# A change to a kernel

A Trainium2 kernel in raw Bass. Each change is traced through the code before it is run; then its result is given, and at the end why.

## The inputs

From the reference program:

~~~python
D_MODEL = 1024
BATCH = 1
SEQ = 1024
DEPTH = 2
A_HEADS = 4
A_QK_DIM = 64
A_V_DIM = 2 * A_QK_DIM
A_QK_COLS = A_HEADS * 2 * A_QK_DIM
A_WIDTH = A_HEADS * A_V_DIM
ROPE_THETA = 500000.0
ROPE_DIM = A_QK_DIM // 4
Q_BLOCK = 128
NEG_INF = -1e30
C_WIDTH = 512
CONV_WIDTH = 3
R_HEADS = 4
R_QK_DIM = 64
R_V_DIM = 2 * R_QK_DIM
R_QK_COLS = R_HEADS * R_QK_DIM
R_WIDTH = R_HEADS * R_V_DIM
R_CHUNK = 128
RET_THETA = 10000.0
N_BRANCH = 3
BRANCH_WIDTH = 512
EPS = 1e-6
SPLIT_SIZES = (A_QK_COLS, A_QK_COLS, A_WIDTH, A_WIDTH,
               C_WIDTH, C_WIDTH, C_WIDTH, C_WIDTH,
               R_QK_COLS, R_QK_COLS, R_WIDTH, R_WIDTH,
               N_BRANCH * D_MODEL)
IN_COLS = sum(SPLIT_SIZES)
D_MIX = D_MODEL
CONV_WIDTH_2 = D_MIX // 4
CONV_GROUPS = 4
CONV_K = 31
MLA_HEADS = 8
MLA_NOPE = 64
MLA_ROPE = 32
MLA_QK = MLA_NOPE + MLA_ROPE
MLA_V = 64
MLA_WIDTH = MLA_HEADS * MLA_V
Q_LORA = 768
KV_LORA = 256
ROPE_THETA_2 = 10000.0
SG_HEADS = 4
SG_CHUNK = 128
def setup_inputs(seed=0):
    out = dict(first_inputs(seed))
    for name, value in second_inputs(seed + 1).items():
        if name != "x":
            out[name + "_2"] = value
    return out
def setup_inputs(seed=0):
    import zlib
    import numpy as np
    out = dict(_drawn_inputs(seed))
    spreads = {}
    factors = {'attn_subln_g': 8.0,
     'final_norm_g': 3.452,
     'conv_b_2': 4.823,
     'conv_ln_g_2': 35.232,
     'conv_ln_b_2': 64.0,
     'conv_pw_b_2': 45.36,
     'q_norm_g_2': 4.593,
     'qk_q_g_2': 5.279,
     'qk_k_g_2': 4.459,
     'sg_ln_g_2': 64.0,
     'sg_ln_b_2': 200.0,
     'sg_b_2': 6.468,
     'branch_norm_g_2': 5.282}
    for name, (base, spread) in spreads.items():
        noise = np.random.default_rng([zlib.crc32(name.encode()), seed]).standard_normal(out[name].shape)
        drawn = base * np.exp(spread * noise) if base else spread * noise
        out[name] = __import__('jax').numpy.asarray(drawn.astype(out[name].dtype))
    for name, factor in factors.items():
        out[name] = (out[name] * factor).astype(out[name].dtype)
    return out
~~~

## The kernel

This version passes the check below. Parts that the changes do not touch are left out, as marked.

~~~python
from contextlib import ExitStack
import math
import numpy as np
import concourse.bass as bass
from concourse import mybir
F32 = mybir.dt.float32
F32R = mybir.dt.float32r
BF16 = mybir.dt.bfloat16
ALU = mybir.AluOpType
ACT = mybir.ActivationFunctionType
AX_X = mybir.AxisListType.X
class Group:
    pass
P = 128
SEQ, D_MODEL, DEPTH = 1024, 1024, 2
KT = D_MODEL // P
NT = SEQ // P
HALF = SEQ // 2
# ... lines 19 to 21 left out
A_QK = 64
# ... lines 23 to 30 left out
B1_SLOTS = [([("vt", 0, 0)], [("q", 1, 0), ("x0", 0, 0, True)]),
            ([("vt", 0, 1)], [("q", 1, 1), ("x0", 0, 1, True)]),
# ... lines 33 to 39 left out
B2_PRELUDE = [("q", 0, 0, 0), ("kv", 0, 0, 0), ("q", 0, 1, 0), ("st", 0, 0, 0), ("ks", 0, 0, 0), ("vt", 0, 0, 0),
              ("kv", 0, 1, 0), ("st", 0, 1, 0), ("q", 0, 0, 1), ("ks", 0, 1, 0), ("vt", 0, 1, 0), ("kv", 0, 0, 1),
              ("st", 0, 0, 1)]
B2_STEPS = [([], [("ks", 0, 0, 1)]),
            ([("q", 0, 1, 1)], []),
            ([("st", 0, 1, 1)], [("vt", 0, 0, 1)]),
            ([("kv", 0, 1, 1)], [("ks", 0, 1, 1)]),
            ([("vt", 0, 1, 1)], [("q", 1, 0, 0)]),
            ([("st", 1, 0, 0)], [("kv", 1, 0, 0)]),
            ([("ks", 1, 0, 0)], []),
            ([("vt", 1, 0, 0)], []),
            ([], []),
            ([("q", 1, 1, 0)], []),
            ([("st", 1, 1, 0)], []),
            ([], [("kv", 1, 1, 0)]),
            ([("ks", 1, 1, 0)], []),
            ([("vt", 1, 1, 0)], []),
# ... lines 57 to 62 stand in the diff
O_AT = ((6, 1), (7, 0), (7, 1), (8, 1), (9, 0), (9, 1), (10, 1), (11, 0), (11, 1), (12, 1), (13, 0), (13, 1), (14, 0),
        (14, 1), (15, 0), (15, 1))
O_STEPS = {at: (O_ORDER[n // 2], n % 2) for n, at in enumerate(O_AT)}
def pair_pieces(p, i, behind):
    out = [(kind, p + dp, sd, half) for kind, dp, sd, half in B2_STEPS[i][behind] if p + dp < PAIRS]
# ... lines 68 to 72 left out
def all_pair_pieces():
    out = list(B2_PRELUDE)
# ... lines 75 to 93 left out
    for kind, h, half in all_pieces(B1_PRELUDE, B1_SLOTS, HEADS):
# ... lines 95 to 125 left out
    for kind, p, sd, half in all_pair_pieces():
# ... lines 127 to 182 left out
class Ring:
    def __init__(self, name, uses, sem, buffers=2):
# ... lines 185 to 187 left out
        self.filled_sem = sem(f"{name}_filled")
# ... lines 189 to 191 left out
    def filled(self, L, use, j=0):
        return self.filled_sem, L * self.n + self.at[use] + 1 + 2 * j
    def drained(self, L, use, j=0):
# ... lines 195 to 198 left out
    def room(self, L, use, j=0):
# ... lines 200 to 207 left out
    def __init__(self, sem, per_layer, before=0):
        self.sem, self.per, self.before = sem, per_layer, before
    def upto(self, L, k):
        return self.sem, L * self.per + k + self.before
class Chain:
    def __init__(self, sem, base=0):
        self.sem, self.k = sem, base
# ... lines 215 to 220 left out
PAN2 = {p[0]: i for i, p in enumerate(P2)}
# ... lines 222 to 256 left out
def build(nc, x, w1, par1, lamv, finalg, w2, par2, pww, sgw, sgb, consts, ropes, ng, out, xs):
    with ExitStack() as top:
        def sem(name):
            return top.enter_context(nc.semaphore(name))
        def sb(name, shape, dt=F32):
            return top.enter_context(nc.sbuf_tensor(name, shape, dt))
        X = sb("X", [P, KT, SEQ])
        Hhi = sb("Hhi", [P, KT, SEQ], F32R)
        Hlo = sb("Hlo", [P, KT, SEQ], F32R)
        stage = sb("stage", [P, 2, KT * P])
        Whi = sb("Whi", [P, 2, KT * P], F32R)
        Wlo = sb("Wlo", [P, 2, KT * P], F32R)
# ... lines 269 to 277 left out
        psA = top.enter_context(nc.psum_tensor("psA", [P, 2, SEQ], F32))
        psT = top.enter_context(nc.psum_tensor("psT", [P, 2, SEQ], F32))
        env = Group()
        env.nc, env.x, env.par1, env.lamv, env.finalg, env.ng = nc, x, par1, lamv, finalg, ng
        env.par2, env.pww, env.sgw, env.sgb, env.consts = par2, pww, sgw, sgb, consts
        env.ropes, env.out, env.xs, env.X, env.Hhi, env.Hlo = ropes, out, xs, X, Hhi, Hlo
        env.Whi, env.Wlo, env.ident, env.ones, env.identb = Whi, Wlo, ident, ones, identb
        env.maskb, env.rope, env.epsc, env.psA, env.psT, env.sem, env.gg = maskb, rope, epsc, psA, psT, sem, gg
        s = env.s = Group()
        s.credit, s.w_split, s.w_hi, s.panel_begun = credit, sem("w_split"), sem("w_hi"), sem("panel_begun")
        s.w_loaded = [sem("w_loaded0"), sem("w_loaded1")]
        env.out_filled, env.x_ready = Tally(sem("out_filled"), 2 * KT), Tally(sem("x_ready"), 2 * KT)
        env.saved = [Tally(sem(f"saved{half}"), 16) for half in (0, 1)]
        env.sq_done, env.sq_added = Tally(sem("sq_done"), 2 * KT), Tally(sem("sq_added"), 2 * (KT - 1))
        env.summed, env.rstd = Tally(sem("summed"), 2), Tally(sem("rstd"), 2)
        env.h_scaled, env.h_hi, env.h_lo = (Tally(sem(n), 2 * KT) for n in ("h_scaled", "h_hi", "h_lo"))
        env.par2_in = sem("par2_in")
# ... lines 295 to 312 left out
        def _(pool):
            pool.memset(credit[:, 0:1], 0.0).then_inc(s.w_split, 2)
            pool.memset(credit[:, 1:2], 0.0).then_inc(s.panel_begun, 1)
            pool.wait_ge(s.w_split, 2)
            for w_dram, panels, the_runs, base in parts:
                NP = len(panels)
                with pool.Fori(0, DEPTH) as L:
                    for p0, pairs, sizes, off in the_runs:
                        with pool.Fori(0, pairs) as i:
                            for b in (0, 1):
                                n = sizes[b]
                                pool.wait_ge(s.w_loaded[b], (L * (NP // 2) + p0 // 2 + 1 + base // 2 + i) * 16)
                                pool.wait_ge(s.panel_begun, L * NP + p0 + b + 1 + base + i * 2)
# ... lines 326 to 344 left out
def three_pass_half(pe, dst, whi, wlo, rhi, rlo, nk, M, half, begun, arrived=None):
    c = slice(half * HALF, (half + 1) * HALF)
    for k in range(nk):
        if arrived is not None:
            arrived(k)
        cols = slice(k * M, (k + 1) * M)
        for w, r, end in ((whi, rhi, False), (whi, rlo, False), (wlo, rhi, True)):
            mm = pe.matmul(dst[0:M], w[:, cols], r[k][:, c], start=k == 0 and w is whi and r is rhi,
                           stop=k == nk - 1 and end)
            if begun is not None:
                mm.then_inc(begun, 1)
                begun = None
    return mm
# ... lines 358 to 364 left out
        cols = slice(k * M, (k + 1) * M)
# ... lines 366 to 381 left out
def cols(half):
    return slice(half * HALF, (half + 1) * HALF)
def squares_added(n):
    return n if n < KT else n - 1
def first_block(env):
    nc, X, Hhi, Hlo, rope, ident, ones = env.nc, env.X, env.Hhi, env.Hlo, env.rope, env.ident, env.ones
    psA, psT, identb, maskb, epsc = env.psA, env.psT, env.identb, env.maskb, env.epsc
    SCALE = A_QK ** -0.5
    with ExitStack() as ctx:
        def sem(name):
            return env.sem("b1_" + name)
        def sb(name, shape, dt=F32):
            return ctx.enter_context(nc.sbuf_tensor("b1_" + name, shape, dt))
# ... lines 395 to 398 left out
        rraw = sb("rraw", [P, 2, SEQ])
        par = sb("par", [P, DEPTH, C1.n])
        cur = sb("cur", [P, C1.n])
        fing = sb("fing", [P, KT])
# ... lines 403 to 413 left out
        A = Ring("b1A", a_uses, env.sem)
# ... lines 415 to 424 left out
        out_filled, x_ready, sq_done, sq_added = env.out_filled, env.x_ready, env.sq_done, env.sq_added
        summed, rstd, h_scaled, h_hi, h_lo = env.summed, env.rstd, env.h_scaled, env.h_hi, env.h_lo
# ... lines 427 to 433 left out
        sq2_done, sq2_added, summed2, mean2, root2, both, x_fin = (
            sem(n) for n in ("sq2_done", "sq2_added", "summed2", "mean2", "root2", "both", "x_fin"))
# ... lines 436 to 450 left out
        CX, CB = ([HELD.get((n, c), wk[:, t]) for c in range(B1_TILES)] for n, t in (("cx", 4), ("cb", 5)))
# ... lines 452 to 454 left out
        PR = [[X[:, 4], X[:, 5]], [X[:, 6], X[:, 7]]]
        TMP, ROT = upad[:, 2:2 + HALF], upad[:, 2 + HALF:]
        XT = [first[:, 0], first[:, 1]] + [wk[:, t] for t in range(2, NT)]
        Y, JUNK = [rtab[:, 0:D_MODEL], rraw[:, 0]], psT[:, 1]
# ... lines 459 to 465 stand in the diff
                return psT[:, 0, cols(t % 2)]
            return psA[:, t % 2, HALF:]
        Q, KK, V = wk[:, 0], wk[:, 1], wk[:, 2]
        RSQ, R_ROT, R_RAWV = upad[:, 2:], rraw[:, 0], rraw[:, 1]
# ... lines 470 to 485 left out
        def head_rows(h):
            return slice((h % 2) * A_QK, (h % 2 + 1) * A_QK)
        def ring_of(use):
            return (A, psA) if use in A.at else (T, psT)
# ... lines 490 to 492 left out
                sp.dma_start(XT[t], x_tiles[t]).then_inc(x_in[t], 16)
            for k, dst in ((K.ones, ones[:]), (K.mask, MASK)):
                sp.dma_start(dst, env.consts[:, k:k + P]).then_inc(consts_in, 16)
        env.r_rot, env.x_fin = r_rot, x_fin
# ... lines 497 to 503 stand in the diff
                pe.wait_ge(*h_scaled.upto(DEPTH - 1, KT))
            pe.matmul(ROOT2, ones[:], SQSUM2[:, cols(half)], start=True, stop=True).then_inc(summed2, 1)
        def sums(pe, L, half):
            pe.wait_ge(*sq_added.upto(L - 1, (KT - 1) * (half + 1)))
            if half:
                pe.wait_ge(*h_scaled.upto(L - 1, KT))
            pe.matmul(RSTD, ones[:], SQSUM[:, cols(half)], start=True, stop=True).then_inc(summed.sem, 1)
        env.last_sums = last_sums
        def tensor(pe):
            def panel(L, name, rhi, rlo, nk=KT, j=0, arrived=None):
# ... lines 514 to 517 left out
                three_pass(pe, psA[:, A.buf(name)], env.Whi[:, p % 2], env.Wlo[:, p % 2],
                           [rhi[:, k] for k in range(nk)], [rlo[:, k] for k in range(nk)], nk, P, s.panel_begun)\
                    .then_inc(A.filled_sem, 1)
            def half_panel(L, name, half):
# ... lines 522 to 525 left out
                mm = three_pass_half(pe, psA[:, A.buf(name), cols(half)], env.Whi[:, p % 2], env.Wlo[:, p % 2],
                                     [Hhi[:, k] for k in range(KT)], [Hlo[:, k] for k in range(KT)], KT, P, half,
                                     s.panel_begun if half else None)
                if half:
                    mm.then_inc(A.filled_sem, 1)
            def full(dst, lhsT, rhs, start=True, stop=True):
                for h in (0, 1):
                    c = slice(h * HALF, (h + 1) * HALF)
# ... lines 534 to 539 left out
            def scores(L, h, q):
                n = (q + 1) * P
                for c in (0, 1):
                    use = ("s", h, q, c)
                    if A.before(use):
                        pe.wait_ge(*A.room(L, use))
                if q == 0:
                    pe.wait_ge(*rotated.upto(L, 4 * h + 4))
                for k0 in range(0, n, HALF):
                    k1 = min(n, k0 + HALF)
                    for c in (0, 1):
                        dst, rows = psA[:, A.buf(("s", h, q, c))], slice(c * A_QK, (c + 1) * A_QK)
                        pe.matmul(dst[:, k0:k1], AQ[h % 2][rows, q * P:n], AK[h % 2][rows, k0:k1], start=True,
                                  stop=k1 < n)
                for c in (0, 1):
                    dst = psA[:, A.buf(("s", h, q, c))]
                    pe.matmul(dst[:, q * P:n], identb[:], maskb[:], start=False, stop=True)\
                        .then_inc(A.filled_sem, 1)
            def piece(L, use):
# ... lines 559 to 565 left out
                c, psF = slice(half * HALF, (half + 1) * HALF), bank(use)
# ... lines 567 to 569 left out
                if kind == "vt":
# ... lines 571 to 575 left out
                if kind in ("q", "k", "v", "z") or kind in EARLY:
                    mm = three_pass_half(pe, psF, env.Whi[:, p % 2], env.Wlo[:, p % 2],
                                         [Hhi[:, k] for k in range(KT)], [Hlo[:, k] for k in range(KT)], KT, P,
                                         half, s.panel_begun if half == (kind == "k" and h == 0) else None,
                                         arrived if kind == "q" and h == 0 else None)
                elif kind == "vt":
# ... lines 582 to 585 left out
                mm.then_inc(F.filled_sem, 1)
            def values(L, h, g):
# ... lines 588 to 595 left out
                mm.then_inc(AV.filled_sem, 1)
            def attention(L):
# ... lines 598 to 610 left out
                for h in range(HEADS):
                    for q in range(NT):
# ... lines 613 to 623 left out
                        for use in turns(h, q):
                            k0 = 4 * use[-1]
                            pe.wait_ge(*F.room(L, use))
                            turn(bank(use), PR[q % 2][0][:, k0 * P:], min(4, q + 1 - k0)).then_inc(F.filled_sem, 1)
# ... lines 628 to 637 left out
            def turn_keys(L, pr):
# ... lines 639 to 641 left out
                turn(psT[:, T.buf(use)], KZ, NT).then_inc(T.filled_sem, 1)
            def turn_values(L, h):
# ... lines 644 to 646 left out
                turn(psT[:, T.buf(use)], R_RAWV, NT).then_inc(T.filled_sem, 1)
            def chunk_scores(L, h):
# ... lines 649 to 655 left out
                mm.then_inc(ring.filled_sem, 1)
            def chunk_states(L, h):
                use, rows = ("kv", h), head_rows(h)
                pe.wait_ge(*T.drained(L, ("rvt", h)))
                if h % 2 == 0:
                    pe.wait_ge(*T.drained(L, ("ks", h // 2)))
# ... lines 662 to 666 left out
                mm.then_inc(T.filled_sem, 1)
            def chunk_outputs(L, h):
# ... lines 669 to 680 left out
                mm.then_inc(ring.filled_sem, 1)
            def head_squares(L, h):
# ... lines 683 to 685 left out
                full(psT[:, T.buf(use)], ones[:], RSQ).then_inc(T.filled_sem, 1)
            def turn_normed(tiles):
                for t in tiles:
# ... lines 689 to 691 left out
                    turn(psA[:, t % 2], Y[t % 2], KT).then_inc(y_turned, 1)
            def turn_tokens(half):
                for t in range(4 * half, 4 * half + 4):
# ... lines 695 to 698 left out
                    turn(psA[:, t % 2], XT[t], KT).then_inc(x_turned, 1)
            pe.wait_ge(consts_in, 48)
            turn_normed(range(4))
            for L in range(DEPTH):
# ... lines 703 to 750 left out
                for n, (half, j) in enumerate(OUTS):
# ... lines 752 to 756 left out
                    if n >= 2:
                        pe.wait_ge(*x_ready.upto(L, n - 1))
                    else:
                        pe.wait_ge(*A.drained(L, ("branch", 2, KT - 2 + n)))
                    three_pass_half(pe, OUT[n % 2], env.Whi[:, p % 2], env.Wlo[:, p % 2],
                                    [Hhi[:, k] for k in range(KT)], [Hlo[:, k] for k in range(KT)], KT, P, half,
                                    s.panel_begun, None if j else arrived).then_inc(out_filled.sem, 1)
# ... lines 764 to 768 left out
        def scalar(act):
            def root(L, use, dst, mean, done, cols=SEQ):
# ... lines 771 to 774 left out
                act.activation(dst, dst, ACT.Exp, scale=-0.5).then_inc(done, 1)
            def take(L, use, dst, func=ACT.Copy, j=0):
                act.wait_ge(*A.filled(L, use, j))
                act.activation(dst, psA[:, A.buf(use)], func).then_inc(A.freed(use), 1)
# ... lines 779 to 786 left out
            def piece(L, use):
# ... lines 788 to 801 left out
                elif kind == "ss":
                    n = 2 * h + half
                    act.wait_ge(*F.filled(L, use))
                    act.activation(TMP, psF, ACT.Ln, bias=epsc[:, 0:1], scale=1.0 / P).then_inc(F.freed(use), 1)
                    act.wait_ge(*F.drained(L, use))
                    act.activation(TMP, TMP, ACT.Exp, scale=-0.5).then_inc(a_rs.sem, 1)
# ... lines 808 to 816 left out
            def attention(L):
# ... lines 818 to 840 left out
                act.activation(lam[:, 2:4], lam[:, 0:2], ACT.Exp).then_inc(lam_exp.sem, 1)
# ... lines 842 to 844 left out
                if L == 0:
                    act.dma_start(rtab[:], env.consts[:, K.dmask:K.n]).then_inc(rtab_in, 16)
                    act.dma_start(fing[:], env.finalg).then_inc(rtab_in, 16)
# ... lines 848 to 880 left out
            def gates(L, i):
                with act.Fori(0, KT // 2) as jj:
                    for b in (0, 1):
# ... lines 884 to 886 left out
                        act.activation(wk[:, GATES[i] + b], psA[:, A.buf(use)], ACT.Sigmoid)\
                            .then_inc(A.freed(use), 1)
            def keys(L, pr):
                act.wait_ge(*T.filled(L, ("ks", pr)))
                act.activation(KS, psT[:, T.buf(("ks", pr))], ACT.Copy).then_inc(T.freed(("ks", pr)), 1)
# ... lines 892 to 902 left out
            def normed_tokens(t):
                act.wait_ge(x_in[t], 16)
                tok_step.step(act, act.activation(JUNK, XT[t], ACT.Square, accum_out=tok[:, 0, t:t + 1]))
                tok_step.step(act, act.activation(tok[:, 0, t:t + 1], tok[:, 0, t:t + 1], ACT.Ln, bias=epsc[:, 0:1],
                                                  scale=1.0 / D_MODEL))
                act.activation(tok[:, 1, t:t + 1], tok[:, 0, t:t + 1], ACT.Exp, scale=-0.5).then_inc(tok_rs, 1)
            def high_tokens(t):
                act.wait_ge(y_turned, t + 1)
                act.activation(Hhi[:, :, t * P:(t + 1) * P], by_chunk(psA[:, t % 2]), ACT.Copy).then_inc(h_hi.sem, 2)
            def copy_tokens(half):
                for t in range(4 * half, 4 * half + 4):
                    act.wait_ge(x_turned, t + 1)
                    act.activation(X[:, :, t * P:(t + 1) * P], by_chunk(psA[:, t % 2]), ACT.Copy).then_inc(x_copied, 1)
                act.wait_ge(x_copied, 4 * half + 4)
                act.dma_start(xs_v[:, :, cols(half)], X[:, :, cols(half)]).then_inc(saved[half].sem, 16)
            def norm_root(L, half):
                act.wait_ge(*summed.upto(L - 1, half + 1))
# ... lines 920 to 926 stand in the diff
                act.activation(MEAN2, MEAN2, ACT.Exp, scale=-0.5).then_inc(root2, 1)
            def high(L, half, t):
                act.wait_ge(*h_scaled.upto(L - 1, half * KT + t + 1))
                act.activation(Hhi[:, t, cols(half)], scaled_tile(L, half, t), ACT.Copy).then_inc(h_hi.sem, 1)
# ... lines 931 to 946 left out
            for L in range(DEPTH):
# ... lines 948 to 991 left out
                for n, (half, j) in enumerate(OUTS):
# ... lines 993 to 997 left out
                    act.wait_ge(*x_ready.upto(L, n + 1))
# ... lines 999 to 1020 left out
            act.wait_ge(x_fin, KT)
            act.dma_start(xs_v[:, :, cols(0)], X[:, :, cols(0)]).then_inc(saved[0].sem, 16)
        def vector(dve):
# ... lines 1024 to 1218 left out
            def low_tokens(t):
                c = slice(t * P, (t + 1) * P)
                dve.wait_ge(*h_hi.upto(0, 2 * t + 2))
                dve.tensor_tensor(Hlo[:, :, c], by_chunk(psA[:, t % 2]), Hhi[:, :, c].bitcast(F32), ALU.subtract)\
                    .then_inc(h_lo.sem, 2)
            def scaled(L, half, t):
                if half * KT + t >= 2:
                    dve.wait_ge(*h_lo.upto(L, half * KT + t - 1))
                if t == 0:
                    dve.wait_ge(*((both, half + 1) if L == DEPTH else rstd.upto(L - 1, half + 1)))
                gain, root = (env.gg, MEAN2) if L == DEPTH else (cur[:, C1.norm:C1.norm + KT], RSTD)
                dve.scalar_tensor_tensor(out=scaled_tile(L, half, t), in0=X[:, t, cols(half)], scalar=gain[:, t:t + 1],
                                         in1=root, op0=ALU.mult, op1=ALU.mult).then_inc(h_scaled.sem, 1)
            def low(L, half, t):
                dve.wait_ge(*h_hi.upto(L, half * KT + t + 1))
                dve.tensor_tensor(Hlo[:, t, cols(half)], scaled_tile(L, half, t), Hhi[:, t, cols(half)].bitcast(F32), ALU.subtract)\
# ... lines 1235 to 1240 left out
                    if t == KT - 1:
                        low(L, half, t)
            def means(half):
                dve.wait_ge(*rstd.upto(DEPTH - 1, half + 1))
# ... lines 1245 to 1257 stand in the diff
                c = cols(half)
                if j == 0:
                    return
                if j > 1:
# ... lines 1262 to 1286 left out
            for L in range(DEPTH):
# ... lines 1288 to 1297 left out
                for c in range(B1_TILES):
                    dve.wait_ge(*A.filled(L, ("cc", c)))
                    conv_taken(("cx", c))
                    dve.tensor_tensor(upad[:, 2:], psA[:, A.buf(("cc", c))], CX[c], ALU.mult)\
# ... lines 1302 to 1343 left out
                for n, (half, j) in enumerate(OUTS):
# ... lines 1345 to 1349 left out
                    dve.tensor_tensor(X[:, j, c], OUT[n % 2], BACK[n % KT], ALU.add).then_inc(x_ready.sem, 1)
                    if n:
                        add_out_square(L, n - 1)
                    if n == KT:
                        if L + 1 < DEPTH:
                            layer_params(L + 1)
                        else:
                            dve.wait_ge(env.par2_in, 32)
                            step(dve.tensor_tensor(env.gg[:], fing[:], env.norm2, ALU.mult))
                    if n == KT + 2 and L + 1 == DEPTH:
# ... lines 1360 to 1372 stand in the diff
        def last_finished(dve):
            for j in range(KT):
                dve.scalar_tensor_tensor(out=X[:, j, cols(1)], in0=X[:, j, cols(1)], scalar=fing[:, j:j + 1], in1=RSTD,
                                         op0=ALU.mult, op1=ALU.mult).then_inc(x_fin, 1)
        env.last_finished = last_finished
        return load_inputs, tensor, scalar, vector
def second_block(env):
    nc, X, Hhi, Hlo, rope, ident, ones = env.nc, env.X, env.Hhi, env.Hlo, env.rope, env.ident, env.ones
    psA, psT, identb, maskb, epsc = env.psA, env.psT, env.identb, env.maskb, env.epsc
    SCALE = M_QK ** -0.5
    with ExitStack() as ctx:
        def sem(name):
            return env.sem("b2_" + name)
        def sb(name, shape, dt=F32):
            return ctx.enter_context(nc.sbuf_tensor("b2_" + name, shape, dt))
# ... lines 1388 to 1404 left out
        A = Ring("b2A", a_uses, env.sem)
# ... lines 1406 to 1416 left out
        out_filled, x_ready, sq_done, sq_added = env.out_filled, env.x_ready, env.sq_done, env.sq_added
        summed, rstd, h_scaled, h_hi, h_lo = env.summed, env.rstd, env.h_scaled, env.h_hi, env.h_lo
# ... lines 1419 to 1451 left out
        SQ, RSTD, M_ROOT = bank_of((last + 1) % 3), bank_of((last + 2) % 3), psAV
        HT, MT, OUT_BANKS = [bank_of(last), psAV], [bank_of(last), RSTD], [psA[:, b, cols(h)] for h in (0, 1) for b in (0, 1)]
# ... lines 1454 to 1487 left out
        env.norm2 = par[:, 0, C2.norm:C2.norm + KT]
# ... lines 1489 to 1494 left out
        env.load_params2 = load_params
        def sums(pe, L, half):
# ... lines 1497 to 1501 left out
            pe.matmul(RSTD, ones[:], SQSUM[:, cols(half)], start=True, stop=True).then_inc(summed.sem, 1)
        def tensor(pe):
            def panel(L, name, nk=KT, M=P, j=0, tiles=None, dst=None, done=None, first=True, last=True, arrived=None,
# ... lines 1505 to 1507 left out
                if dst is None:
                    if A.before(name):
                        pe.wait_ge(*A.room(L, name, j))
                    dst, done = psA[:, A.buf(name)], A.filled_sem
# ... lines 1512 to 1526 left out
            def total(L, use, sums):
                pe.wait_ge(*T.room(L, use))
                full(psT[:, T.buf(use)], ones[:], sums).then_inc(T.filled_sem, 1)
            def scores(L, p, i):
                q, sd = i // 2, i % 2
                use, keys = ("s", p, i), (K0[p % 2][sd], K1[sd])
                pe.wait_ge(*A.room(L, use))
                if q in (0, 4):
                    pe.wait_ge(*q_rot.upto(L, half_at(p, sd, q // 4) + 1))
                    pe.wait_ge(*k_done.upto(L, half_at(p, sd, q // 4) + 1))
                dst, n = psA[:, A.buf(use)], (q + 1) * P
                for g in range(q // 4 + 1):
                    k0, k1 = g * HALF, min(n, (g + 1) * HALF)
                    pe.matmul(dst[:, k0:k1], Q[sd][:, q * P:n], keys[g][:, 0:k1 - k0], start=True, stop=k1 < n)
                pe.matmul(dst[:, q * P:n], identb[:], maskb[:], start=False, stop=True).then_inc(A.filled_sem, 1)
            def piece(L, use):
# ... lines 1543 to 1546 left out
                c, psF = slice(half * HALF, (half + 1) * HALF), bank(use)
                if kind == "kv" and u_first(use):
                    latent_split(half * KT + KT - 1)
                if kind in ("q", "kv", "o"):
                    w = PAN2[("o", sd) if kind == "o" else ("qkv", 2 * p + sd, half)]
# ... lines 1552 to 1563 left out
                if kind in ("q", "kv"):
                    nk, t0 = (Q_LORA_T, 0) if kind == "q" else (KV_LORA_T, Q_LORA_T)
                    mm = three_pass_half(pe, psF, env.Whi[:, w % 2, t0 * P:], env.Wlo[:, w % 2, t0 * P:],
                                         [Hhi[:, t0 + k] for k in range(nk)], [Hlo[:, t0 + k] for k in range(nk)],
                                         nk, P, half, s.panel_begun if kind == "q" else None,
                                         (lambda k: latent_split(half * KT + k)) if kind == "q" and u_first(use)
                                         else None)
                elif kind == "o":
                    mm = three_pass_half(pe, psF, env.Whi[:, w % 2], env.Wlo[:, w % 2], [Hhi[:, k] for k in O_TILES],
                                         [Hlo[:, k] for k in O_TILES], len(O_TILES), P, half,
                                         None if half else s.panel_begun)
# ... lines 1575 to 1579 left out
                elif kind == "ks":
# ... lines 1581 to 1588 left out
                mm.then_inc(F.filled_sem, 1)
            def values(L, p, g):
                for use in F.last_of(("t", p, 1, 4 * g + 3, g), ("vt", p, 1, g)):
# ... lines 1592 to 1599 left out
                        v = (V0[p % 2], V1)[k // 4][sd]
                        mm = pe.matmul(psAV[side_rows(sd), c0:], v[:, b * M_V:(b + 1) * M_V], WT[sd][:, k, c0:],
                                       start=k == 0, stop=k == 4 * g + 3)
                mm.then_inc(AV.filled_sem, 1)
            def attention(L):
# ... lines 1605 to 1613 stand in the diff
                            scores(L, p, i + 2)
                        elif p + 1 < PAIRS:
                            scores(L, p + 1, i + 2 - STEPS)
                        for use in pair_pieces(p, i, 0):
                            piece(L, use)
# ... lines 1619 to 1623 left out
                        for use in turns(p, i % 2, i // 2):
                            k0 = 4 * use[-1]
                            pe.wait_ge(*F.room(L, use))
                            turn(bank(use), PR[i % 2][:, k0 * P:], min(4, i // 2 + 1 - k0)).then_inc(F.filled_sem, 1)
# ... lines 1628 to 1633 stand in the diff
                        if half == 0 and k == KT // 2 and L:
# ... lines 1635 to 1651 stand in the diff
                    pe.wait_ge(copied, t - 1)
                for j in range(KT):
                    mm = pe.transpose(psT[:, t % 2, j * P:(j + 1) * P], X[:, j, t * P:(t + 1) * P], ident[:])
                mm.then_inc(turned, 1)
            pe.wait_ge(env.par2_in, 32)
            for L in range(DEPTH):
                opening(L)
                for name, nk, M in P2[2:PAN2[("cq", 2)]]:
# ... lines 1660 to 1672 left out
                for m in (0, 1):
                    pe.wait_ge(*A.room(L, ("pw", m)))
                    for k in (0, 1):
                        mm = full(psA[:, A.buf(("pw", m))], pww[:, k * 2 * P + m * P:k * 2 * P + (m + 1) * P],
                                  YC[:, k], k == 0, k == 1)
                    mm.then_inc(A.filled_sem, 1)
# ... lines 1679 to 1681 left out
                for t in (0, 1):
                    pe.wait_ge(*s_act.upto(L, t + 1))
                    pe.wait_ge(*T.room(L, ("vst", t)))
                    turn(psT[:, T.buf(("vst", t))], VG[:, t], NT).then_inc(T.filled_sem, 1)
# ... lines 1686 to 1688 left out
                mm.then_inc(T.filled_sem, 1)
                panel(L, ("zm", 1))
                pe.wait_ge(*T.drained(L, "wgt"))
                for t in (0, 1):
                    pe.wait_ge(*T.drained(L, ("vst", t)))
                    pe.wait_ge(*A.room(L, ("sg", t)))
                    for n in range(NT):
                        for g in (0, 1):
                            mm = pe.matmul(psA[g * 64:(g + 1) * 64, A.buf(("sg", t)), n * P:(n + 1) * P],
                                           VG[:, t, n * P + g * 64:n * P + (g + 1) * 64],
                                           WG[:, (2 * t + g) * P:(2 * t + g + 1) * P], start=True, stop=True)
                    mm.then_inc(A.filled_sem, 1)
# ... lines 1701 to 1710 left out
                panel(L, ("kr", 1), KT // 2, P, tiles=range(KT // 2, KT), dst=psT[:, T.buf("kr")],
                      done=T.filled_sem, first=False)
# ... lines 1713 to 1718 left out
                for n, (half, j) in enumerate(OUTS):
# ... lines 1720 to 1724 left out
                    w, part = PAN2[("p", j // 2, half)], slice(j % 2 * HALF, (j % 2 + 1) * HALF)
                    pe.wait_ge(s.w_split, BASE2 + L * NP + w + 3)
                    if n >= 4:
                        pe.wait_ge(*x_ready.upto(2 + L, n - 3))
                    three_pass_half(pe, OUT_BANKS[n % 4], env.Whi[:, w % 2, part], env.Wlo[:, w % 2, part],
                                    [Hhi[:, 2 + k] for k in range(4)], [Hlo[:, 2 + k] for k in range(4)], 4, P, half,
                                    None if j % 2 else s.panel_begun, None if j else y_split)\
# ... lines 1732 to 1739 left out
        def scalar(act):
            def root(L, use, dst, mean, done, rows=slice(0, P)):
# ... lines 1742 to 1746 left out
                act.activation(dst[rows], dst[rows], ACT.Exp, scale=-0.5).then_inc(done, 1)
            def take(L, use, dst, func=ACT.Copy):
                act.wait_ge(*A.filled(L, use))
                act.activation(dst, psA[:, A.buf(use)], func).then_inc(A.freed(use), 1)
# ... lines 1751 to 1761 left out
            def exps(L, p, i):
# ... lines 1763 to 1765 left out
                act.activation(PR[sd][:, 0:n], psA[:, A.buf(use), 0:n], ACT.Exp, bias=negmax[:, sd:sd + 1],
                               scale=q_root[:, p % 2, sd, q:q + 1], accum_out=rowsum[:, sd:sd + 1])\
                    .then_inc(A.freed(use), 1)
            def piece(L, use):
# ... lines 1770 to 1774 left out
                if kind == "q":
                    act.activation(QSQ[sd][QK], psF[QK], ACT.Square)
                    act.activation(Q[sd][:, c], psF, ACT.Copy, scale=cur[:, C2.qg:C2.qg + 1]).then_inc(F.freed(use), 1)
# ... lines 1778 to 1789 left out
                elif kind == "ks":
                    act.activation(RK, psF, ACT.Ln, bias=epsc[:, 0:1], scale=1.0 / M_QK).then_inc(F.freed(use), 1)
                    act.wait_ge(*F.drained(L, use))
                    act.activation(RK, RK, ACT.Exp, scale=-0.5).then_inc(k_rs.sem, 1)
                elif kind == "mb":
                    act.activation(M_ROOT, psF, ACT.Ln, bias=epsc[:, 0:1], scale=1.0 / 512).then_inc(F.freed(use), 1)
                    act.wait_ge(*F.drained(L, use))
                    act.activation(M_ROOT, M_ROOT, ACT.Exp, scale=-0.5).then_inc(m_rs.sem, 1)
# ... lines 1798 to 1835 left out
            def fill(L, i):
# ... lines 1837 to 1840 left out
                elif i == 5:
                    act.wait_ge(*k_done.upto(L, 2 * M_HEADS))
                    act.wait_ge(*F.filled(L, ("vt", p_last, 1, 1)))
# ... lines 1844 to 1858 left out
            def norm_root(L, half):
                act.wait_ge(*summed.upto(1 + L, half + 1))
                root_step.step(act, act.activation(RSTD, RSTD, ACT.Ln, bias=epsc[:, 0:1], scale=1.0 / D_MODEL))
                act.activation(RSTD, RSTD, ACT.Exp, scale=-0.5).then_inc(rstd.sem, 1)
# ... lines 1863 to 1869 left out
            for L in range(DEPTH):
# ... lines 1871 to 1881 left out
                if L == 0:
                    act.wait_ge(env.x_fin, 2 * KT)
# ... lines 1884 to 1950 left out
                for n, (half, j) in enumerate(OUTS):
# ... lines 1952 to 1956 left out
                    if L + 1 < DEPTH:
                        act.wait_ge(*x_ready.upto(2 + L, n + 1))
# ... lines 1959 to 1977 left out
        def vector(dve):
# ... lines 1979 to 2016 left out
            def low_latent(L, j, half):
                c = cols(half)
                dve.wait_ge(*l_hi.upto(L, half * KT + j + 1))
                split_low(Hlo[:, j, c], X[:, j, c], Hhi[:, j, c]).then_inc(l_lo.sem, 1)
# ... lines 2021 to 2029 left out
            def piece(L, use):
                kind, p, sd, half = use
                c, u, psF = slice(half * HALF, (half + 1) * HALF), half_at(p, sd, half), bank(use)
# ... lines 2033 to 2036 left out
                elif kind == "ks":
# ... lines 2038 to 2042 left out
                elif kind == "vt":
# ... lines 2044 to 2050 left out
            def add_square(L, t, half=0, c=slice(0, SEQ)):
# ... lines 2052 to 2055 left out
            def final(L, half, t):
                c = slice(half * HALF, (half + 1) * HALF)
# ... lines 2058 to 2062 left out
            def low(L, half, t):
                c = slice(half * HALF, (half + 1) * HALF)
                dve.wait_ge(*y_hi.upto(L, 4 + 4 * half + t + 1))
                split_low(Hlo[:, 2 + t, c], MT[t % 2] if half else ZM[:, t, c], Hhi[:, 2 + t, c]).then_inc(y_lo.sem, 1)
            def fill(L, i):
                if i in (3, 5):
                    for m in (i - 3, i - 2):
                        j = O_TILES[m]
                        dve.wait_ge(*y_hi.upto(L, m + 1))
                        split_low(Hlo[:, j], Y_CS[j], Hhi[:, j]).then_inc(y_lo.sem, 1)
                elif i == 11:
                    add_square(L, 3, 0, slice(0, HALF))
# ... lines 2075 to 2088 left out
            def h_normed(L, half, tiles):
                c = cols(half)
                for t in tiles:
                    if t == 0:
                        dve.wait_ge(*rstd.upto(1 + L, half + 1))
                    if half * KT + t >= 2:
                        dve.wait_ge(*h_lo.upto(2 + L, half * KT + t - 1))
                    scale_by(HT[t % 2], C2.norm + t, RSTD, src=X[:, t, c]).then_inc(h_scaled.sem, 1)
                    for done in ((t - 1,) if t else ()) + ((t,) if t == KT - 1 else ()):
                        dve.wait_ge(*h_hi.upto(2 + L, half * KT + done + 1))
                        split_low(Hlo[:, done, c], HT[done % 2], Hhi[:, done, c]).then_inc(h_lo.sem, 1)
            def values(L, p, g):
                y = ZM[:, p, g * HALF:(g + 1) * HALF]
# ... lines 2102 to 2109 stand in the diff
                for use in B2_PRELUDE[-2:]:
                    piece(L, use)
                late = []
                for p in range(PAIRS):
                    for i in range(STEPS):
# ... lines 2115 to 2130 left out
                        for use in pair_pieces(p, i, 0) + pair_pieces(p, i, 1):
                            if use[0] == "vt" or use in pair_pieces(p, i, 0) and use[0] == "o":
# ... lines 2133 to 2144 left out
                add_square(L, 3, 1, slice(HALF, SEQ))
            def maxima(L, p, i):
# ... lines 2147 to 2150 left out
                step(dve.reduce_max(rowmax[:, b:b + 1], psA[:, A.buf(use), 0:(q + 1) * P], AX_X, negate=True))
# ... lines 2152 to 2158 left out
            for L in range(DEPTH):
# ... lines 2160 to 2228 left out
                for n, (half, j) in enumerate(OUTS):
                    c = cols(half)
                    dve.wait_ge(*out_filled.upto(2 + L, n + 1))
                    dve.tensor_tensor(X[:, j, c], OUT_BANKS[n % 4], stash(j, half), ALU.add).then_inc(x_ready.sem, 1)
# ... lines 2233 to 2290 left out
def _tables():
# ... lines 2292 to 2300 left out
    scale = f(A_QK ** -0.5)
# ... lines 2302 to 2314 left out
    for n, inv, half, size, base in ((0, inv_a, 8, 64, 0), (1, inv_r, 32, 64, 0), (2, inv_m, 16, 128, 64)):
# ... lines 2316 to 2386 left out
~~~

## The check

Each version is built for the chip and then run in the instruction-level simulator with its race detector on. The run must end, and the outputs must be finite and agree with the reference within bounds. A version can fail by a data race, a semaphore race, a deadlock, NaN or inf, wrong values, a read of memory that it has not written, or a refusal by the build. The simulator fills memory that was never written with NaN and refuses most reads of bytes that still belong to an earlier tile.

## Change 1, to the kernel above

~~~diff
--- before.py
+++ after.py
@@ -57,6 +57,9 @@
             ([("q", 1, 0, 1)], []),
             ([("st", 1, 0, 1)], [("kv", 1, 0, 1)])]
 LATE_LATENTS = {("q", 0, 0, 0): (0, 1, 2), ("q", 0, 1, 0): (3, 4, 5, 6, 7)}
+LATE_LOWS = {("q", 0, 0, 0): (0, 1, 2), ("q", 0, 0, 1): (3, 4, 5, 6, 7)}
+B2_HANDLED = [("q", 0, 0, 0), ("q", 0, 1, 0), ("vt", 0, 0, 0), ("ks", 0, 0, 0), ("q", 0, 0, 1), ("ks", 0, 1, 0),
+              ("vt", 0, 1, 0)]
 PAIRS = M_HEADS // 2
 STEPS = 2 * NT
 O_TILES, O_ORDER = (0, 1, 6, 7), (2, 3, 4, 5, 0, 1, 6, 7)
@@ -459,7 +462,6 @@
         GAIN, MASK = rraw[:, 1], lamt[:]
         SQSUM, SQSUM2, BACK = wk[:, 7], upad[:, 2:], [wk[:, 3 + n // 2, cols(n % 2)] for n in range(KT)]
         OUT, RSTD, ROOT2 = [psA[:, b, 0:HALF] for b in (0, 1)], psT[:, 1, HALF:], psT[:, 1, 0:HALF]
-        LAST_RSTD = [rraw[:, 1, 0:HALF], RSTD]
         SQ, SQ2, MEAN2, ROOT1 = (psT[:, 1, 0:HALF], psT[:, 0, 0:HALF]), psT[:, 0, HALF:], rraw[:, 0, 0:HALF], rraw[:, 0, HALF:]
         def scaled_tile(L, half, t):
             if L == DEPTH and half:
@@ -497,7 +499,7 @@
         def last_sums(pe, half):
             pe.wait_ge(*sq_added.upto(DEPTH - 1, (KT - 1) * (half + 1)))
             if half:
-                pe.wait_ge(*rstd.upto(DEPTH - 1, 1))
+                pe.wait_ge(x_fin, KT)
             pe.matmul(RSTD, ones[:], SQSUM[:, cols(half)], start=True, stop=True).then_inc(summed.sem, 1)
             pe.wait_ge(sq2_added, (KT - 1) * (half + 1))
             if half:
@@ -920,7 +922,7 @@
                 root_step.step(act, act.activation(RSTD, RSTD, ACT.Ln, bias=epsc[:, 0:1], scale=1.0 / D_MODEL))
                 if L == DEPTH:
                     act.activation(ROOT1, RSTD, ACT.Exp, scale=-0.5)
-                act.activation(LAST_RSTD[half] if L == DEPTH else RSTD, RSTD, ACT.Exp, scale=-0.5).then_inc(rstd.sem, 1)
+                act.activation(RSTD, RSTD, ACT.Exp, scale=-0.5).then_inc(rstd.sem, 1)
             def root_twice(half):
                 act.wait_ge(mean2, 2 * half + 2)
                 root_step.step(act, act.activation(MEAN2, MEAN2, ACT.Ln, bias=epsc[:, 0:1], scale=1.0 / D_MODEL))
@@ -1245,13 +1247,13 @@
                 dve.wait_ge(summed2, half + 1)
                 dve.tensor_tensor(MEAN2, ROOT2, ROOT1, ALU.mult).then_inc(mean2, 1)
                 dve.wait_ge(mean2, 2 * half + 1)
-                dve.tensor_tensor(MEAN2, MEAN2, LAST_RSTD[half], ALU.mult).then_inc(mean2, 1)
+                dve.tensor_tensor(MEAN2, MEAN2, RSTD, ALU.mult).then_inc(mean2, 1)
             def joined(half):
                 dve.wait_ge(root2, half + 1)
-                dve.tensor_tensor(MEAN2, MEAN2, LAST_RSTD[half], ALU.mult).then_inc(both, 1)
+                dve.tensor_tensor(MEAN2, MEAN2, RSTD, ALU.mult).then_inc(both, 1)
             def finished(half, j):
                 c = cols(half)
-                dve.scalar_tensor_tensor(out=X[:, j, c], in0=X[:, j, c], scalar=fing[:, j:j + 1], in1=LAST_RSTD[half],
+                dve.scalar_tensor_tensor(out=X[:, j, c], in0=X[:, j, c], scalar=fing[:, j:j + 1], in1=RSTD,
                                          op0=ALU.mult, op1=ALU.mult).then_inc(x_fin, 1)
             def add_out_square(L, n):
                 half, j = OUTS[n]
@@ -1360,13 +1362,11 @@
                         means(0)
                         joined(0)
                     normed(L + 1, 0, NORM_AT.get(n, ()))
-                    if n == 2 * KT - 2 and L + 1 == DEPTH:
+                    if n >= 2 * KT - 2 and L + 1 == DEPTH:
                         for t in range(4):
-                            finished(0, t)
+                            finished(0, n % 2 * 4 + t)
                 add_out_square(L, 2 * KT - 1)
                 if L + 1 == DEPTH:
-                    for t in range(4, KT):
-                        finished(0, t)
                     means(1)
                     joined(1)
                 normed(L + 1, 1, range(KT))
@@ -1605,9 +1605,9 @@
                 for use in B2_PRELUDE[:-2]:
                     piece(L, use)
                 scores(L, 0, 0)
-                scores(L, 0, 1)
                 for use in B2_PRELUDE[-2:]:
                     piece(L, use)
+                scores(L, 0, 1)
                 for p in range(PAIRS):
                     for i in range(STEPS):
                         if i + 2 < STEPS:
@@ -1628,6 +1628,21 @@
                         for use in pair_pieces(p, i, 1):
                             piece(L, use)
                 values(L, PAIRS - 1, 1)
+            def both_panels(L, h_split):
+                c = cols(1)
+                pe.wait_ge(*x_ready.upto(1 + L, 16))
+                for k in range(KT):
+                    h_split(k)
+                    w = slice(k * P, (k + 1) * P)
+                    for b, name in enumerate((("g", 0), ("a", 0))):
+                        p = PAN2[name] % 2
+                        pe.matmul(psA[:, b, c], env.Whi[:, p, w], Hhi[:, k, c], start=k == 0, stop=False)
+                        pe.matmul(psA[:, b, c], env.Whi[:, p, w], Hlo[:, k, c], start=False, stop=False)
+                        mm = pe.matmul(psA[:, b, c], env.Wlo[:, p, w], Hhi[:, k, c], start=False, stop=k == KT - 1)
+                        if b and k == 0:
+                            mm.then_inc(s.panel_begun, 1)
+                        if k == KT - 1:
+                            mm.then_inc(A.filled_sem, 1)
             def opening(L):
                 for half in (0, 1):
                     def h_split(k):
@@ -1635,17 +1650,18 @@
                             sums(pe, L, 1)
                         pe.wait_ge(*h_hi.upto(2 + L, half * KT + k + 1))
                         pe.wait_ge(*h_lo.upto(2 + L, half * KT + k + 1))
+                    if half:
+                        break
                     for b, name in enumerate((("g", 0), ("a", 0))):
-                        if L == 0 and half == 0 and b:
+                        if L == 0 and b:
                             env.last_sums(pe, 1)
                         p = PAN2[name]
                         pe.wait_ge(s.w_split, BASE2 + L * NP + p + 3)
-                        pe.wait_ge(*x_ready.upto(1 + L, (15 + b if L == 0 else 13 + b + 2 * half) if half == 0 or L else 16))
-                        mm = three_pass_half(pe, psA[:, b, cols(half)], env.Whi[:, p % 2], env.Wlo[:, p % 2],
-                                             [Hhi[:, k] for k in range(KT)], [Hlo[:, k] for k in range(KT)], KT, P,
-                                             half, s.panel_begun if half == b else None, None if b else h_split)
-                        if half:
-                            mm.then_inc(A.filled_sem, 1)
+                        pe.wait_ge(*x_ready.upto(1 + L, 15 + b if L == 0 else 13 + b))
+                        three_pass_half(pe, psA[:, b, cols(0)], env.Whi[:, p % 2], env.Wlo[:, p % 2],
+                                        [Hhi[:, k] for k in range(KT)], [Hlo[:, k] for k in range(KT)], KT, P,
+                                        0, None if b else s.panel_begun, None if b else h_split)
+                both_panels(L, h_split)
             def turn_out(t):
                 pe.wait_ge(*x_ready.upto(1 + DEPTH, 16 if t >= 4 else 8))
                 if t >= 2:
@@ -2102,8 +2118,8 @@
                 dve.wait_ge(*AV.filled(L, (p, g)))
                 dve.tensor_tensor(y, y, psAV, ALU.mult).then_inc(AV.freed((p, g)), 1)
             def attention(L):
-                for use in B2_PRELUDE[:-2]:
-                    for j in LATE_LATENTS.get(use, ()):
+                for use in B2_HANDLED:
+                    for j in LATE_LOWS.get(use, ()):
                         low_latent(L, j, 1)
                     piece(L, use)
                 maxima(L, 0, 0)
~~~

### Trace

1. The hunks in order.
- Tables: new `LATE_LOWS` and `B2_HANDLED`, two orderings for the second block's vector prelude.
- `LAST_RSTD` goes away. It was `rraw[:, 1, 0:HALF]` in SBUF for half 0 and `RSTD` for half 1.
- `last_sums(half=1)`: the wait on `rstd` becomes `pe.wait_ge(x_fin, KT)`.
- `norm_root`: the last Exp writes `RSTD` in place for both halves, in `psT[:, 1, HALF:]`.
- `means`, `joined`, `finished` read `RSTD`.
- `finished(0, ...)`: tiles 0-3 at n=14 and tiles 4-7 at n=15, instead of after the loop.
- Tensor attention: `scores(L, 0, 1)` moves behind the last two prelude pieces.
- `both_panels`: new, interleaves panels g and a for half 1 in `psA[:, 0:2, HALF:]`, with `panel_begun` and `A.filled_sem`.
- `opening`: half 0 stays a loop, half 1 goes to `both_panels`.
- Vector attention walks `B2_HANDLED` with `LATE_LOWS`.

2. Operand legality for `dve.tensor_tensor(MEAN2, MEAN2, RSTD, ALU.mult)`. The Trainium skill's PSUM page says a VectorE instruction may take only one tensor input from PSUM. Unpacking the line `SQ, SQ2, MEAN2, ROOT1 = (psT..., psT...), psT[:, 0, HALF:], rraw[:, 0, 0:HALF], rraw[:, 0, HALF:]` gives SQ the tuple, SQ2 the psT slice, and MEAN2 the SBUF slice `rraw[:, 0, 0:HALF]`. So only `RSTD` is in PSUM. `finished` takes X (SBUF), `fing` (SBUF) and `RSTD`; also one. Legal.

3. Does half 0's `RSTD` survive until its last reader? The vector order is means(0), joined(0), `finished(0, 0..3)` at n=14, `finished(0, 4..7)` at n=15 (`n % 2 * 4 + t` gives 4,5,6,7). Each increments `x_fin`, so it reaches 8 after the last reader. The next writer is the half-1 sum on the tensor engine, now behind `x_fin >= 8`. The removed `rstd` wait held off ACT's half-0 accesses. These still precede, since means(0) waits `rstd.upto(DEPTH - 1, 1)`. `ROOT1` in half 1 is written behind `summed`, hence behind means(0) as well. The new wait closes this one.

4. Can that wait hang? `last_sums(pe, 1)` comes after panel g of half 0, which needs `h_hi` and `h_lo` for half 0. The vector engine produces its part in `normed(L + 1, 0, NORM_AT...)`, ahead of the `finished` calls of the same n. At n=15 `finished` needs only `RSTD` and X, and `out_filled` for n=15 was issued by the tensor engine earlier. Then `add_out_square(L, 15)` supplies the last squares, and means(1) waits for `rstd`, which follows from `last_sums`. No cycle. ACT's `act.wait_ge(x_fin, KT)` before its save of half 0 is met earlier than before.

5. Does `finished` overwrite X before `scaled` reads it? At n=14 and n=15 it follows `normed` of that n, and previously tiles 4-7 came straight after the loop with only the call `add_out_square(L, 2 * KT - 1)` in between. `NORM_AT` is not printed, but the order relative to `normed` is unchanged.

6. `both_panels`: closure and banks. `opening` defines `h_split` again in the second iteration and then breaks, so half is 1 and the waits are `upto(2 + L, 8 + k + 1)`. Banks: `psA[:, 0, HALF:]` and `psA[:, 1, HALF:]` are 512 fp32 each, two separate banks, so two open groups with `start` at k=0 do not clear each other. At L=0 those banks were half 0's `scaled_tile` buffers; their readers signalled `h_hi` and `h_lo` for half 0 before. At L=1 `x_ready.upto(2, 16)` shows every output bank drained. The `A.filled_sem` increments come g then a at k=7, two in all, as before.

7. `both_panels`: the weight buffers. The pool engine waits, for the panel at `p0 + b`, on `s.panel_begun >= L * NP + p0 + b + 1 + base + i * 2`. The memset gives `panel_begun` 1 at the start. Taking L=0 with base removed:
- panel 0 needs 1;
- panel 1 needs 2, i.e. panel 0 begun;
- panel 2 needs 3, i.e. panels 0 and 1 begun.

Panel p goes to `Whi[:, p % 2]`, so panel 2 replaces panel 0, which is g, in `Whi[:, 0]` and `Wlo[:, 0]`. The rule is thus: "panel 1 begun" must imply "panel 0 no longer read".

8. How the old code met that rule. `s.panel_begun if half == b` put the a increment on the first matmul of a in half 1. The issue order was g half 0, a half 0, g half 1, a half 1, so that first matmul followed every read of g. The skill's TensorE page has matmuls starting and completing in program order, so the value 3 meant g was done.

9. The new order by hand, half 1.
- k=0: g Whi·Hhi, g Whi·Hlo, g Wlo·Hhi, then a the same three; `if b and k == 0: mm.then_inc(s.panel_begun, 1)` fires on the sixth matmul. With g's increment from half 0 (`None if b else s.panel_begun`) the count is 1 + 2 = 3.
- k=1: `h_split(1)` waits for `h_hi` and `h_lo` of tile 9, then g reads `env.Whi[:, 0, 128:256]` and `env.Wlo[:, 0, 128:256]`.
- k=4: g reads columns 512:640.
- k=7: g reads columns 896:1024, the last read of panel 0.

So 21 matmuls still read buffer 0 after the value that hands buffer 0 to the pool.

10. Is anything else between them? The pool's other printed wait is `w_loaded[b]`, which concerns the staging buffer for panel 2 and needs nothing of g's later reads. The splitting lines 326 to 344 are left out. The printed lines offer `panel_begun` as the guard of the weight buffers, and the tensor side increments nothing between k=0 and k=7. `A.filled_sem` at k=7 goes to the consumers of psA; no printed line ties the pool to it. Moreover `h_split(k)` stalls the tensor engine between k values for two further engines' work, so the pool has time to write while g's columns are still to be read. The write at panel 2 and the g reads at k=1..7 are unordered on overlapping bytes. The same occurs for L=1.

11. The remaining hunks. `B2_HANDLED` swaps vt and ks for pair side 0: the tensor engine issues ks first, and ACT's printed line frees the ks bank (`act.activation(RK, psF, ACT.Ln...)`), so the vector engine waiting for vt first holds no bank that vt needs on the printed lines. Lows 3-7 of half 1 now come before q(0,0,1), the tensor engine's first half-1 latent reader, so they arrive in time. The prelude entries dropped are kv and st only; the part of the vector `piece` that might handle them is partly left out. `scores(L, 0, 1)` moves past kv and st of half 1; ring assignments are unseen. Nothing there fails on the printed lines, and it comes after the opening.

12. Weighing. The `RSTD` changes hold through `x_fin`. The early increment of `panel_begun` in `both_panels` releases g's weight buffer after one eighth of its half-1 reads, on every schedule, and it is met at the first opening of the second block. The detector should report it as an access to Whi or Wlo with no order between the pool's write and the matmul's read; wrong values would be the consequence if it went unreported. The forecast is a data race.

Verdict before the run: it fails with a data race (chance of passing: 6 in 100).

### Result

The version failed with a data race.

~~~text
RaceCondition: Single-core race (core 0)
WRITE(Whi) without proper synchronization with prior op READ(Whi) which is PE instruction #9774, but this WRITE is only synchronized with PE instructions through #9772.
Prior Instruction I-9859 :  PE Matmult out=[dt.float32@psA_set+512:[[2048, 128], [1, 512]]] in=[dt.float32r@Hlo_set+1536:[[8192, 128], [1, 512]], dt.float32r@Whi_set+128:[[2048, 128], [1, 128]]] start_tensor_calc=False stop_tensor_calc=False tile_size=(128, 128) tile_position=(0, 0) 
Current Instruction I-826 :  PL TensorTensor wait:S[panel_begun]>=R[Pool_tmp_823] out=[dt.float32r@Whi_set:[[2048, 128], [1, 1024]]] in=[dt.float32@stage_set:[[2048, 128], [1, 1024]], dt.float32@credit_set:[[2, 128], [0, 1024]]] op=AluOpType.add  update:S[w_hi]++1
~~~

## Trying a fix

Steps 9 and 10 found this fault. The prior read, #9774 (I-9859), is g's second k=1 matmul: Whi+128 is tile 1, Hlo+1536 its half 1. The current write I-826 refills Whi's buffer 0 after waiting on panel_begun, covered only through #9772.

~~~diff
--- before.py
+++ after.py
@@ -1637,9 +1637,9 @@
                     for b, name in enumerate((("g", 0), ("a", 0))):
                         p = PAN2[name] % 2
-                        pe.matmul(psA[:, b, c], env.Whi[:, p, w], Hhi[:, k, c], start=k == 0, stop=False)
+                        mm = pe.matmul(psA[:, b, c], env.Whi[:, p, w], Hhi[:, k, c], start=k == 0, stop=False)
+                        if b and k == KT - 1:
+                            mm.then_inc(s.panel_begun, 1)
                         pe.matmul(psA[:, b, c], env.Whi[:, p, w], Hlo[:, k, c], start=False, stop=False)
                         mm = pe.matmul(psA[:, b, c], env.Wlo[:, p, w], Hhi[:, k, c], start=False, stop=k == KT - 1)
-                        if b and k == 0:
-                            mm.then_inc(s.panel_begun, 1)
                         if k == KT - 1:
                             mm.then_inc(A.filled_sem, 1)
~~~

The increment moves to a's first matmul at k=7, after g's last read, so panel 2 can enter buffer 0 only then. Panel 3 still waits for panel 2's begin, after a's last read. The count stays one per panel, and no matmul of both_panels waits for panel 2, so no cycle forms. The matmul bearing A.filled_sem keeps a single increment. The remaining risk is the reordered attention prelude, whose ring and vector lines are partly unseen. Chance of passing: 86 in 100.

The patched version passed the check.

The pass confirms that moving `panel_begun` to a's first matmul at k = 7 ends the race; the patched version was not run on a chip. The patch cures the fault and keeps the g/a interleaving. It gives up the early release of buffer 0. By the same rule the increment could follow g's last matmul directly, but that matmul already carries `A.filled_sem`, and this form was not run. The `RSTD`, `B2_HANDLED` and `scores` hunks passed together, none tested alone.

## Why change 1 failed

The rule comes from the code: the increment that releases a buffer must follow the buffer's last read, unless another wait orders the refill after that read. The passing kernel issued all of g's half 1 before a's first matmul of half 1, which carries the increment (`half == b`), and matmuls complete in program order (step 8).

The fault could show on a chip too: the skill's overview calls unsynchronised access to one memory by two engines a real hazard, and g's output could be formed in part from the next panel's weights (not run).

The trace in hindsight. Steps 7 to 9 decided it, and they hold: the released value 3, the increment on the sixth matmul, and 21 later reads of buffer 0.

Step 7 took g as panel 0 although `P2` is not printed; buffer 0 in the message fits that. Step 10 left open whether the omitted splitting lines held a second guard; the message shows none. Step 5 rested on the unseen `NORM_AT`, and step 11 on unseen ring assignments and parts of `piece`. The patched version keeps the `RSTD`, `x_fin`, `B2_HANDLED` and `scores` changes and passes, which settles those doubts for the simulator only.

To carry over. When two weight panels that were used one after the other are interleaved, check each "begun" increment that stood for "the previous panel is finished": list the reads of the released buffer that now follow it.
